# A change to a kernel

A Trainium2 kernel in raw Bass. Each change is traced through the code before it is run; then its result is given, and at the end why.

## The inputs

From the reference program:

~~~python
D_MODEL = 1024
BATCH = 1
SEQ = 256
DEPTH = 2
DEC_BATCH = 1
DEC_SEQ = 512
PAST_LEN = 128
N_MIXERS = 2
N_A_LAYERS = (DEPTH + 1) // 2
N_B_LAYERS = DEPTH // 2
HA = 16
Q_LORA = 384
KV_LORA = 256
DN = 64
DR = 32
DV = 64
ROPE_THETA_A = 10000.0
HB = 16
KVB = 8
HD = 128
ROPE_THETA_B = 10000.0
GRID_W = 64
N_EXPERTS = 16
EXPERT_FF = 1024
EC_CAPACITY_FACTOR = 2
Q_BLOCK = 128
RMS_EPS = 1e-6
kernel_name = "hybrid_mla_axialgqa_ec_moe_encoder"
_drawn_inputs = setup_inputs
def setup_inputs(seed: int = 0) -> dict:
    key = jax.random.key(seed)
    ks = jax.random.split(key, 24)
    def nrm(k, shape, scale):
        return jax.random.normal(k, shape, dtype=jnp.float32) * scale
    def gain(k, shape):
        return 1.0 + 0.01 * jax.random.normal(k, shape, dtype=jnp.float32)
    D = D_MODEL
    return {
        "x_prompt": nrm(ks[0], (BATCH, SEQ, D), 1.0),
        "x_sample": nrm(ks[1], (DEC_BATCH, DEC_SEQ, D), 1.0),
        "g_attn_a": gain(ks[2], (N_A_LAYERS, D)),
        "w_in_a": nrm(ks[3], (N_A_LAYERS, D, Q_LORA + KV_LORA + DR), D ** -0.5),
        "g_q_a": gain(ks[4], (N_A_LAYERS, Q_LORA)),
        "w_uq_a": nrm(ks[5], (N_A_LAYERS, Q_LORA, HA * (DN + DR)), Q_LORA ** -0.5),
        "g_kv_a": gain(ks[6], (N_A_LAYERS, KV_LORA)),
        "w_ukv_a": nrm(ks[7], (N_A_LAYERS, KV_LORA, HA * (DN + DV)), KV_LORA ** -0.5),
        "w_o_a": nrm(ks[8], (N_A_LAYERS, HA * DV, D), (HA * DV) ** -0.5),
        "g_attn_b": gain(ks[9], (N_B_LAYERS, D)),
        "w_qkv_b": nrm(ks[10], (N_B_LAYERS, D, (HB + 2 * KVB) * HD), D ** -0.5),
        "g_qn_b": gain(ks[11], (N_B_LAYERS, HD)),
        "g_kn_b": gain(ks[12], (N_B_LAYERS, HD)),
        "w_o_b": nrm(ks[13], (N_B_LAYERS, HB * HD, D), (HB * HD) ** -0.5),
        "g_ffn": gain(ks[14], (DEPTH, D)),
        "w_router": nrm(ks[15], (DEPTH, D, N_EXPERTS), D ** -0.5),
        "w_gate": nrm(ks[16], (DEPTH, N_EXPERTS, D, EXPERT_FF), D ** -0.5),
        "w_up": nrm(ks[17], (DEPTH, N_EXPERTS, D, EXPERT_FF), D ** -0.5),
        "w_down": nrm(ks[18], (DEPTH, N_EXPERTS, EXPERT_FF, D), EXPERT_FF ** -0.5),
        "g_final": gain(ks[19], (D,)),
    }
def setup_inputs(seed=0):
    import zlib
    import numpy as np
    out = dict(_drawn_inputs(seed))
    spreads = {}
    factors = {'g_attn_a': 7.171,
     'g_q_a': 8.0,
     'g_kv_a': 8.0,
     'g_attn_b': 8.0,
     'g_qn_b': 8.0,
     'g_kn_b': 8.0,
     'g_ffn': 3.274,
     'g_final': 5.678}
    for name, (base, spread) in spreads.items():
        noise = np.random.default_rng([zlib.crc32(name.encode()), seed]).standard_normal(out[name].shape)
        drawn = base * np.exp(spread * noise) if base else spread * noise
        out[name] = jnp.asarray(drawn.astype(out[name].dtype))
    for name, factor in factors.items():
        out[name] = (out[name] * factor).astype(out[name].dtype)
    return out
~~~

## The kernel

This version passes the check below. Parts that the changes do not touch are left out, as marked.

~~~python
from contextlib import ExitStack
import numpy as np
import concourse.bass as bass
from concourse import mybir
F32 = mybir.dt.float32
F32R = mybir.dt.float32r
U32 = mybir.dt.uint32
ALU = mybir.AluOpType
ACT = mybir.ActivationFunctionType
AX = mybir.AxisListType
P = 128
D = 1024
KD = D // P
PROMPT, SAMPLE = 256, 512
N = PROMPT + SAMPLE
TILES = N // P
PROMPT_TILES = PROMPT // P
EPS = 1e-6
HEADS = 16
GROUPS = HEADS // 2
Q_LORA, KV_LORA, DN, DR, DV = 384, 256, 64, 32, 64
KQ, KKV = Q_LORA // P, KV_LORA // P
W_IN = Q_LORA + KV_LORA + DR
ARENA_FREE_A = KD * W_IN + KQ * HEADS * (DN + DR) + KKV * HEADS * (DN + DV)
HD = 128
# ... lines 26 to 33 left out
UNITS = [(0, 0), (0, 1), (2, 0), (4, 0), (2, 1), (4, 1)]
NU = len(UNITS)
SLOTS = 12
SLOT = 2 * D
SPLITS = 4
def keys_of(unit):
    return (0, PROMPT_TILES) if UNITS[unit][0] < PROMPT_TILES else (PROMPT_TILES, TILES - PROMPT_TILES)
def wait(engine, semaphore, count):
    if isinstance(count, int) and count <= 0:
        return
    engine.wait_ge(semaphore, count)
class Space:
    def __init__(self, nc, stack, prefix):
        self.nc, self.stack, self.prefix, self.sems = nc, stack, prefix, []
    def sb(self, name, shape, dtype=F32):
        return self.stack.enter_context(self.nc.sbuf_tensor(self.prefix + name, shape, dtype))
    def psum(self, name, shape, dtype=F32):
        return self.stack.enter_context(self.nc.psum_tensor(self.prefix + "ps_" + name, shape, dtype))
    def sem(self, name):
        self.sems.append(self.nc.alloc_semaphore(self.prefix + name))
        return self.sems[-1]
# ... lines 55 to 57 left out
def token_rows(x_prompt, x_sample, t):
    if t < PROMPT_TILES:
        return x_prompt[0, t * P:(t + 1) * P, :]
    return x_sample[0, (t - PROMPT_TILES) * P:(t - PROMPT_TILES + 1) * P, :]
def row_broadcast(vector):
    return vector.partition_broadcast(P)
class InputNorm:
    def __init__(self, s, x_tile_of, gain_row, xnT, psum, x, xn, junk, gain, xnT_lo=None):
        self.x_tile_of, self.gain_row, self.xnT, self.ps = x_tile_of, gain_row, xnT, psum
# ... lines 67 to 73 stand in the diff
        self.ssq_ready = s.sem("norm_ssq_ready")
        self.mean_ready = s.sem("norm_mean_ready")
        self.rstd_ready = s.sem("norm_rstd_ready")
        self.xn_ready = s.sem("norm_xn_ready")
        self.turned = s.sem("norm_turned")
        self.copied_act = s.sem("norm_copied_act")
        self.copied_dve = s.sem("norm_copied_dve")
    def act_tile(self, act, t):
        act.wait_ge(self.x_landed[t % 2], 16 * (t // 2 + 1))
        wait(act, self.ssq_ready, t)
        act.activation(self.junk, self.x[:, t % 2, :], ACT.Square,
                       accum_out=self.ssq[:, t:t + 1]).then_inc(self.ssq_ready, 1)
    def act_copy(self, act, t):
        act.wait_ge(self.turned, t + 1)
        if self.xnT_lo is None:
            act.activation(self.xnT[:, 0:KD // 2, t * P:(t + 1) * P], self.ps[:, 0, :, :],
                           ACT.Copy).then_inc(self.copied_act, 1)
        else:
            act.activation(self.xnT[:, :, t * P:(t + 1) * P], self.ps[:, :, :, :].rearrange("p b k n -> p (b k) n"),
                           ACT.Copy).then_inc(self.copied_act, 1)
# ... lines 94 to 100 left out
    def dve_tile(self, dve, t):
# ... lines 102 to 105 left out
        wait(dve, self.turned, t - 1)
        dve.scalar_tensor_tensor(out=self.xn[:, t % 2, :], in0=self.x[:, t % 2, :],
                                 scalar=self.rstd[:, t:t + 1], in1=self.gain,
                                 op0=ALU.mult, op1=ALU.mult).then_inc(self.xn_ready, 1)
    def dve_copy(self, dve, t):
        if self.xnT_lo is None:
            dve.wait_ge(self.turned, t + 1)
            dve.tensor_copy(self.xnT[:, KD // 2:KD, t * P:(t + 1) * P],
                            self.ps[:, 1, :, :]).then_inc(self.copied_dve, 1)
        else:
            dve.wait_ge(self.copied_act, t + 1)
            at = slice(t * P, (t + 1) * P)
            dve.tensor_tensor(self.xnT_lo[:, :, at], self.ps[:, :, :, :].rearrange("p b k n -> p (b k) n"),
                              self.xnT[:, :, at], ALU.subtract).then_inc(self.copied_dve, 1)
    def pe_tile(self, pe, t, ident):
        pe.wait_ge(self.xn_ready, t + 1)
        wait(pe, self.copied_act, t)
        wait(pe, self.copied_dve, t)
        for k in range(KD):
# ... lines 125 to 138 stand in the diff
        self.rinv = s.sb("rinv", [P, 2, 2])
        self.scores_done = s.sem("scores_done")
        self.rowmax_done = s.sem("rowmax_done")
        self.negmax_done = s.sem("negmax_done")
        self.exp_done = s.sem("exp_done")
        self.turned = s.sem("probs_turned")
        self.copied_act = s.sem("probs_copied_act")
        self.copied_dve = s.sem("probs_copied_dve")
        self.rinv_done = s.sem("rinv_done")
        self.pv_done = s.sem("pv_done")
        self.out_done = s.sem("out_done")
        self.stored = [s.sem("stored0"), s.sem("stored1")]
    def pe_scores(self, pe, n, unit, qT, kT, q_index, k_index):
        wait(pe, self.exp_done, 2 * n - 2)
        key, nk = keys_of(unit)
        tile, _ = UNITS[unit]
        for j in range(2):
# ... lines 156 to 161 stand in the diff
        for j in range(2):
            pe.wait_ge(self.exp_done, 2 * n + j + 1)
            wait(pe, self.out_done, 2 * n - 1 + j)
            for k in range(nk):
                last = pe.transpose(self.T[:, j, k, :], self.probs[:, unit % 2, j, k * P:(k + 1) * P], ident)
            last.then_inc(self.turned, 1)
    def pe_pv(self, pe, n, unit, v_of):
        key, nk = keys_of(unit)
        for j in range(2):
            pe.wait_ge(self.copied_act if j == 0 else self.copied_dve, n + 1)
            for k in range(nk):
                last = pe.matmul(self.T[:, j, 0, 0:self.dv], self.probsT[:, j, k, :], v_of(key + k),
                                 start=(k == 0), stop=(k == nk - 1))
            last.then_inc(self.pv_done, 1)
    def act_exp(self, act, n, unit):
        _, nk = keys_of(unit)
        act.wait_ge(self.negmax_done, n + 1)
        wait(act, self.turned, 2 * n - 2)
        wait(act, self.rinv_done, n - 1)
        for j in range(2):
            act.activation(self.probs[:, unit % 2, j, 0:nk * P], self.S[:, unit % 2, j, 0:nk * P], ACT.Exp,
                           bias=self.negmax[:, unit % 2, j:j + 1], scale=self.scale,
                           accum_out=self.rowsum[:, unit % 2, j:j + 1]).then_inc(self.exp_done, 1)
    def act_copy(self, act, n, unit):
        _, nk = keys_of(unit)
        act.wait_ge(self.turned, 2 * n + 1)
        wait(act, self.pv_done, 2 * n - 1)
        act.activation(self.probsT[:, 0, 0:nk, :], self.T[:, 0, 0:nk, :], ACT.Copy).then_inc(self.copied_act, 1)
    def dve_max(self, dve, n, unit):
        _, nk = keys_of(unit)
        dve.wait_ge(self.scores_done, n + 1)
# ... lines 193 to 196 left out
        wait(dve, self.exp_done, 2 * n - 2)
        dve.tensor_scalar(self.negmax[:, unit % 2, :], self.rowmax[:, unit % 2, :], -self.scale, None,
                          ALU.mult).then_inc(self.negmax_done, 1)
    def dve_copy(self, dve, n, unit):
        _, nk = keys_of(unit)
        dve.wait_ge(self.turned, 2 * n + 2)
        wait(dve, self.pv_done, 2 * n)
        dve.tensor_copy(self.probsT[:, 1, 0:nk, :], self.T[:, 1, 0:nk, :]).then_inc(self.copied_dve, 1)
    def dve_rinv(self, dve, n, unit):
        dve.wait_ge(self.exp_done, 2 * n + 2)
        wait(dve, self.out_done, 2 * n)
        dve.reciprocal(self.rinv[:, unit % 2, :], self.rowsum[:, unit % 2, :]).then_inc(self.rinv_done, 1)
    def dve_out(self, dve, g, n, unit, slot, first):
        tile, head = UNITS[unit]
# ... lines 211 to 238 left out
def mla_block(nc, io, shared):
    with ExitStack() as stack:
        s = Space(nc, stack, "a_")
        arena = shared.raw.rearrange("p s n -> p (s n)")
        w_in = arena[:, 0:KD * W_IN].rearrange("p (k n) -> p k n", k=KD)
        at = KD * W_IN
        w_uq = arena[:, at:at + KQ * HEADS * (DN + DR)].rearrange("p (k n) -> p k n", k=KQ)
        at += KQ * HEADS * (DN + DR)
        w_ukv = arena[:, at:at + KKV * HEADS * (DN + DV)].rearrange("p (k n) -> p k n", k=KKV)
        w_ukv_heads = arena[:, at:at + KKV * HEADS * (DN + DV)].rearrange("p (k h n) -> p k h n", k=KKV, n=DN + DV)
        xnT = s.sb("xnT", [P, KD, N])
        c_norm = s.sb("c_norm", [P, 2, Q_LORA + KV_LORA])
        c_gain = s.sb("c_gain", [P, Q_LORA + KV_LORA])
        cT = s.sb("cT", [P, KQ + KKV, N])
        squares = s.sb("c_squares", [P, Q_LORA])
# ... lines 254 to 258 left out
        rope_T = s.sb("rope_T", [P, N])
        kr = s.sb("kr", [P, 2, 3, DR])
        qT = s.sb("qT", [DN + DR, 4, N])
        kT = s.sb("kT", [DN + DR, 4, N])
        V = s.sb("V", [P, 2, TILES, 2 * DV])
        stage_q = s.sb("stage_q", [P, 2, KQ, P])
# ... lines 265 to 271 stand in the diff
                         xn=core.probs.rearrange("p b j n -> p b (j n)"),
                         junk=core.probsT[:, :, :, :].rearrange("p j k n -> p (j k n)"),
                         gain=V[:, :, :, :].rearrange("p b t n -> p (b t n)")[:, 0:D])
        c_raw = core.out[:, :, :, :].rearrange("p b t n -> p b (t n)")[:, :, 0:W_IN]
        c_ps = core.S[:, 1, :, :]
        cT_ps = core.T
        w_in_landed, w_uq_landed, w_ukv_landed = s.sem("w_in_landed"), s.sem("w_uq_landed"), s.sem("w_ukv_landed")
        tables_landed = s.sem("tables_landed")
# ... lines 280 to 290 left out
        def _(sp):
# ... lines 292 to 296 left out
            sp.dma_start(c_gain[:, 0:Q_LORA], row_broadcast(io.g_q_a[0])).then_inc(tables_landed, 16)
            sp.dma_start(c_gain[:, Q_LORA:], row_broadcast(io.g_kv_a[0])).then_inc(tables_landed, 16)
            sp.dma_start(rope_tok[:, :, :, :], io.rope_a_tok).then_inc(tables_landed, 16)
            sp.dma_start(rope_T[2 * DR:, :], io.rope_a_T).then_inc(tables_landed, 16)
# ... lines 301 to 307 left out
            for slot in range(2):
                sp.wait_ge(core.stored[slot], 16 * GROUPS // 2)
        @block.gpsimd
        def _(pool):
# ... lines 312 to 321 left out
            def stage(g):
# ... lines 323 to 325 left out
                for h in range(2):
                    wait(pool, piece_done, NU * g - 2 + h)
                    at = (g * 2 + h) * (DN + DR)
# ... lines 329 to 331 left out
                    pool.tensor_copy(stage_q[:, h, :, DN + DR + DR // 2:],
                                     w_uq[:, :, bass.ds(at + DN, DR // 2)]).then_inc(q_staged, 1)
# ... lines 334 to 347 left out
        def _(act):
            def compressed(t):
# ... lines 350 to 353 left out
                act.activation(c_raw[:, t % 2, SAMPLE:], c_ps[:, 1, 0:W_IN - SAMPLE], ACT.Copy).then_inc(c_copied, 1)
# ... lines 355 to 361 left out
            def turned_c(t):
                act.wait_ge(cT_done, t + 1)
                act.activation(cT[:, 0:4, t * P:(t + 1) * P], cT_ps[:, 0, :, :], ACT.Copy)
                act.activation(cT[:, 4:5, t * P:(t + 1) * P], cT_ps[:, 1, 0:1, :], ACT.Copy).then_inc(cT_copied, 1)
            def piece(g, slot, p):
                act.wait_ge(piece_done, NU * g + p + 1)
                if not (isinstance(g, int) and g < 2):
                    act.wait_ge(core.scores_done, NU * g - NU)
                    act.wait_ge(core.pv_done, 2 * NU * g - 2 * NU)
                bank = core.proj[:, p % 2, :]
# ... lines 372 to 413 left out
        def _(dve):
            def compressed(t):
                raw = c_raw[:, t % 2, :]
                if t == 0:
                    dve.wait_ge(tables_landed, 64)
# ... lines 419 to 440 left out
            def piece(g, slot, p):
# ... lines 442 to 444 left out
                head = 0 if p in (0, 3) else 1
                bank = core.proj[:, p % 2, :]
# ... lines 447 to 458 left out
                if not (isinstance(g, int) and g < 2):
                    dve.wait_ge(core.scores_done, NU * g - NU)
# ... lines 461 to 490 left out
        def _(pe):
# ... lines 492 to 511 left out
            def queries(g, h, out, cols):
# ... lines 513 to 516 left out
            def keys(g, out, cols):
# ... lines 518 to 527 left out
            def piece(g, p):
# ... lines 529 to 531 left out
                bank = core.proj[:, p % 2, :]
# ... lines 533 to 547 left out
            def scores(g, slot, unit):
                tile, head = UNITS[unit]
# ... lines 550 to 560 left out
            pe.wait_ge(cT_copied, PROMPT_TILES)
# ... lines 562 to 569 left out
            def step(g, slot, first, last):
                for unit in range(NU):
                    n = g * NU + unit
                    _, head = UNITS[unit]
# ... lines 574 to 577 left out
                    core.pe_pv(pe, n, unit, lambda t: V[:, slot, t, head * DV:(head + 1) * DV])
                    if unit < NU - 2:
                        scores(g, slot, unit + 2)
                    elif not last:
# ... lines 582 to 584 left out
def gqa_block(nc, io, shared):
    with ExitStack() as stack:
        s = Space(nc, stack, "b_")
# ... lines 588 to 613 stand in the diff
                         xn=core.probs.rearrange("p b j n -> p b (j n)"),
# ... lines 615 to 637 stand in the diff
                sp.dma_start(dst[:, :, 3 * HD:],
                             src[:, :, bass.ds(g * HD + (HEADS + KV_HEADS) * HD, HD)]).then_inc(w_landed[h], 16)
# ... lines 640 to 658 stand in the diff
            with sp.Fori(1, GROUPS // 2 - 1) as i:
                step(i * 2, 0)
                step(i * 2 + 1, 1)
            sp.wait_ge(proj_done, NU * GROUPS)
            sp.dma_start(shared.w_o_b, io.w_o_b[0].rearrange("(k p) n -> p k n", p=P)).then_inc(shared.w_o_landed, 16)
            core.store(sp, GROUPS - 2, 0)
            core.store(sp, GROUPS - 1, 1)
            for slot in range(2):
                sp.wait_ge(core.stored[slot], 16 * GROUPS // 2)
        @block.gpsimd
        def _(pool):
            pool.memset(half[:, :], -0.5).then_inc(half_ready, 1)
            pool.wait_ge(half_ready, 1)
            def table(h):
                gain = gains[:, h // 2, :]
                pool.tensor_tensor(tables[:, :, 0, h, :], rope[:, :, 0, :],
                                   gain.unsqueeze(1).to_broadcast([P, TILES, HD]), ALU.mult).then_inc(tables_ready, 1)
                for axis in range(2):
                    for side in range(2):
                        at, other = axis * 64 + side * 32, axis * 64 + (1 - side) * 32
                        pool.tensor_tensor(tables[:, :, 1, h, at:at + 32], rope[:, :, 1, at:at + 32],
                                           gain[:, other:other + 32].unsqueeze(1).to_broadcast([P, TILES, 32]),
                                           ALU.mult).then_inc(tables_ready, 1)
            def tile(m, t):
                pool.wait_ge(mean_ready, m + 1)
                wait(pool, normed_ready, m)
                pool.tensor_tensor(rstd[:, t % 2, :], mean[:, t % 2, :], half[:, :], ALU.pow).then_inc(rstd_ready, 1)
                pool.wait_ge(rstd_ready, m + 1)
                wait(pool, qkT_done, m - 1)
# ... lines 688 to 691 left out
                wait(pool, roped_ready, m)
                pool.tensor_tensor(straight[:, :, :], normed[:, t % 2, :, :], tables[:, t, 0, :, :],
# ... lines 694 to 696 left out
            pool.wait_ge(tables_landed, 48)
# ... lines 698 to 701 left out
            pool.wait_ge(tables_ready, 5 * 3)
            for t in range(TILES):
                tile(t, t)
            with pool.Fori(1, GROUPS) as g:
                for t in range(TILES):
                    tile(g * NU + t, t)
        @block.scalar
        def _(act):
            def split_high(g, slot, h):
# ... lines 711 to 717 stand in the diff
                bank = core.proj[:, t % 2, :].rearrange("p (h n) -> p h n", h=4)
                act.wait_ge(proj_done, m + 1)
                wait(act, normed_ready, m - 1)
                act.activation(raw[:, t % 2, :, :], bank[:, 0:3, :], ACT.Copy).then_inc(raw_ready, 1)
                wait(act, ssq_ready, m)
                act.activation(squares, bank[:, 0:3, :], ACT.Square).then_inc(sq_ready, 1)
                if not (isinstance(g, int) and g < 2):
                    act.wait_ge(core.pv_done, 2 * NU * g - 2 * NU)
                act.activation(V[:, slot, t, :], bank[:, 3, :], ACT.Copy).then_inc(v_ready, 1)
            def turned(g, slot, t, banks):
                m = g * NU + t
                bank = banks[:, t % 2, :].rearrange("p (h n) -> p h n", h=4)
# ... lines 730 to 737 stand in the diff
                if i < TILES:
                    norm.act_copy(act, i)
                if i == 0:
# ... lines 741 to 746 left out
                if i >= 3:
                    turned(0, 0, i - 3, first_turns)
# ... lines 749 to 751 left out
            def step(g, slot, first, last):
                for unit in range(NU):
                    n = g * NU + unit
                    core.act_copy(act, n, unit)
                    if unit == 0:
# ... lines 757 to 759 left out
                        turned(g, slot, TILES - 1, core.proj)
                        continue
                    if not (last and unit == NU - 1):
                        core.act_exp(act, n + 1, (unit + 1) % NU)
# ... lines 764 to 777 stand in the diff
                wait(dve, mean_ready, m - 1)
                dve.tensor_reduce(ssq[:, t % 2, :], squares, AX.X, ALU.add).then_inc(ssq_ready, 1)
                dve.wait_ge(ssq_ready, m + 1)
                wait(dve, rstd_ready, m - 1)
                dve.tensor_scalar(mean[:, t % 2, :], ssq[:, t % 2, :], 1.0 / HD, EPS,
                                  ALU.mult, ALU.add).then_inc(mean_ready, 1)
            def rotate(m, t):
                dve.wait_ge(normed_ready, m + 1)
                wait(dve, roped_ready, m)
                a = normed[:, t % 2, :, :].rearrange("p h (x s n) -> p (h x) s n", x=2, s=2)
                c = crossed[:, :, :].rearrange("p h (x s n) -> p (h x) s n", x=2, s=2)
                sin = tables[:, t, 1, :, :].rearrange("p h (x s n) -> p (h x) s n", x=2, s=2)
                for side in range(2):
                    dve.tensor_tensor(c[:, :, side, :], a[:, :, 1 - side, :], sin[:, :, side, :],
                                      ALU.mult).then_inc(crossed_ready, 1)
                dve.wait_ge(crossed_ready, 2 * m + 2)
# ... lines 794 to 799 stand in the diff
                    norm.dve_tile(dve, i + 1)
                if i < TILES:
                    norm.dve_copy(dve, i)
                if i == 0:
                    split_low(0, 0, 0)
                    split_low(0, 0, 1)
                if 1 <= i <= TILES:
# ... lines 807 to 812 stand in the diff
            core.dve_max(dve, 1, 1)
            def step(g, slot, first, last):
                for unit in range(NU):
# ... lines 816 to 819 left out
                        rotate(g * NU + TILES - 1, TILES - 1)
                    elif not last:
                        rotate(g * NU + NU + unit - 1, unit - 1)
# ... lines 823 to 831 stand in the diff
        def _(pe):
            def project(g, slot, t):
                m = g * NU + t
                if isinstance(g, int) and g == 0:
                    pe.wait_ge(norm.copied_act, t + 1)
# ... lines 837 to 843 stand in the diff
                        pe.wait_ge(w_split, g * 2 + k // HALF_K + 1)
                    pe.matmul(out, xnT[:, k, at], w_hi[:, slot, k, :], start=(k == 0), stop=False)
                    pe.matmul(out, xnT[:, k, at], w_lo[:, slot, k, :], start=False, stop=False)
                    last = pe.matmul(out, xnT_lo[:, k, at], w_hi[:, slot, k, :], start=False, stop=(k == KD - 1))
                last.then_inc(proj_done, 1)
            def turn(g, t, banks):
# ... lines 850 to 856 stand in the diff
                    last = pe.transpose(banks[:, t % 2, h * HD:(h + 1) * HD], normed[:, t % 2, h, :],
                                        shared.ident[:, :])
# ... lines 859 to 867 stand in the diff
                if 1 <= i <= TILES:
# ... lines 869 to 875 stand in the diff
                for unit in range(NU):
                    n = g * NU + unit
                    core.pe_turn(pe, n, unit, shared.ident[:, :])
# ... lines 879 to 881 left out
                    if unit == 0:
                        turn(g, TILES - 1, core.proj)
                    elif not last:
                        turn(g + 1, unit - 1, core.proj)
                    if unit < NU - 2:
                        scores(g, slot, unit + 2)
                    elif not last:
# ... lines 889 to 891 left out
def output_block(nc, io, shared, layer):
    with ExitStack() as stack:
        s = Space(nc, stack, f"o{layer}_")
        o_dram, w_o = (io.o_a, shared.w_o_a) if layer == 0 else (io.o_b, shared.w_o_b)
        KO = o_dram.shape[1] // P
# ... lines 897 to 900 left out
        w_lo = shared.over_raw(nc, f"o{layer}_w_lo", [P, KO, D], SLOTS - KO // 2)
# ... lines 902 to 909 left out
        junk = s.sb("squares", [P, D])
        gain = s.sb("gain", [P, D])
        w_r = s.sb("w_router", [P, KD, EXPERTS])
        ssq, mean, rstd = s.sb("ssq", [P, TILES]), s.sb("mean", [P, TILES]), s.sb("rstd", [P, TILES])
# ... lines 914 to 932 left out
        TILES_OF = [slice(PROMPT_TILES, TILES), slice(0, PROMPT_TILES)]
        COUNT_OF = [SAMPLE_TILES, PROMPT_TILES]
        PLACES_OF = [slice(0, CAP_S), slice(CAP_S, CAP)]
# ... lines 936 to 938 left out
        small_landed, w_high, w_split = s.sem("small_landed"), s.sem("w_high"), s.sem("w_split")
# ... lines 940 to 942 left out
        ssq_ready, half_ready, mean_ready, rstd_ready = s.sem("ssq"), s.sem("half"), s.sem("mean"), s.sem("rstd")
# ... lines 944 to 951 left out
        def w_hi(k):
            return w_hi_own[:, k % KD, :] if k >= KO - KD else w_hi_raw[:, k, :]
        @block.sync
        def _(sp):
# ... lines 956 to 1009 left out
        def _(pool):
            pool.memset(half[:, :], -0.5).then_inc(half_ready, 1)
            pool.wait_ge(half_ready, 1)
            for i in range(TILES):
# ... lines 1014 to 1017 left out
                pool.tensor_tensor(rstd[:, i:i + 1], mean[:, i:i + 1], half[:, :], ALU.pow).then_inc(rstd_ready, 1)
        @block.scalar
        def _(act):
            def split_high(k):
                act.activation(w_hi(k), w_o[:, k, :], ACT.Copy).then_inc(w_high, 1)
            def copy_oT(i):
                for h in range(HALVES):
                    act.wait_ge(oT_done, HALVES * i + h + 1)
                    wait(act, y_done, 2 * i - 2)
                    act.activation(oT_hi[:, i % 2, h * KD:(h + 1) * KD, :],
                                   oT_ps[:, :, :, :].rearrange("p b k n -> p (b k) n"), ACT.Copy).then_inc(oT_high, 1)
# ... lines 1029 to 1053 left out
        def _(dve):
# ... lines 1055 to 1057 left out
            def low_oT(i):
                for h in range(HALVES):
                    at = slice(h * KD, (h + 1) * KD)
# ... lines 1061 to 1086 left out
            def softmax(part):
                at, count, step = TILES_OF[part], COUNT_OF[part], 4 * part
# ... lines 1089 to 1096 left out
            def softmax_end(part):
                at, count, step = TILES_OF[part], COUNT_OF[part], 4 * part
# ... lines 1099 to 1109 left out
            def choose(part, r):
                first = PLACES_OF[part].start + 8 * r
                at, open_ = slice(first, first + 8), work[part][:, :]
# ... lines 1113 to 1118 left out
            def list_choices(part):
                at = PLACES_OF[part]
# ... lines 1121 to 1166 left out
        def _(pe):
# ... lines 1168 to 1175 left out
            def project(i, part):
                if part == 0:
                    pe.wait_ge(oT_split, HALVES * (i + 1))
                for n in range(2):
# ... lines 1180 to 1182 left out
                    for k in range(part * KO // 4, (part + 1) * KO // 4):
                        if i == 0:
                            pe.wait_ge(w_split, k + 1)
                        high, low = oT_hi[:, i % 2, k, :], oT_lo[:, i % 2, k, :]
# ... lines 1187 to 1240 left out
def moe_block(nc, io, shared, layer):
    with ExitStack() as stack:
        s = Space(nc, stack, f"m{layer}_")
        raw = shared.raw
        hi = s.sb("w_hi", [P, SPLITS, 2, D], F32R)
        lo = s.sb("w_lo", [P, SPLITS, 2, D], F32R)
# ... lines 1247 to 1283 left out
        def _(sp):
# ... lines 1285 to 1306 left out
        def _(pool):
# ... lines 1308 to 1342 left out
        def _(act):
            def high(q, split, slot, landed):
# ... lines 1345 to 1348 left out
            def turned(dst, n):
                act.wait_ge(T_done, n)
                act.activation(dst, T_ps[:, :, 0:CAP], ACT.Copy).then_inc(T_hi, 1)
# ... lines 1352 to 1355 left out
            def down_out(e, done):
                act.wait_ge(split_used, done)
                wait(act, scattered, e * 16)
                act.activation(ye[:, :], down_ps[:, :], ACT.Copy,
                               scale=shared.gate_of[:, bass.ds(e, 1)]).then_inc(ye_ready, 1)
# ... lines 1361 to 1383 left out
        def _(dve):
            def low(q, split, slot):
# ... lines 1386 to 1390 left out
            def turned(dst, high_part, n):
                dve.wait_ge(T_hi, n)
                dve.tensor_tensor(dst, T_ps[:, :, 0:CAP], high_part, ALU.subtract).then_inc(T_lo, 1)
# ... lines 1394 to 1410 left out
        def _(pe):
# ... lines 1412 to 1463 left out
def final_block(nc, io, shared):
    with ExitStack() as stack:
# ... lines 1466 to 1469 left out
        ssq, mean, rstd = s.sb("ssq", [P, TILES]), s.sb("mean", [P, TILES]), s.sb("rstd", [P, TILES])
# ... lines 1471 to 1476 left out
        def _(sp):
# ... lines 1478 to 1485 left out
        def _(act):
# ... lines 1487 to 1490 left out
        def _(pool):
# ... lines 1492 to 1500 left out
        def _(dve):
# ... lines 1502 to 1507 left out
class Tensors:
    def __init__(self, t):
        self.x_prompt, self.x_sample, self.g_attn_a = t["x_prompt"], t["x_sample"], t["g_attn_a"]
        self.w_in_a, self.g_q_a, self.w_uq_a = t["w_in_a"], t["g_q_a"], t["w_uq_a"]
        self.g_kv_a, self.w_ukv_a, self.w_o_a = t["g_kv_a"], t["w_ukv_a"], t["w_o_a"]
        self.g_attn_b, self.w_qkv_b, self.g_qn_b = t["g_attn_b"], t["w_qkv_b"], t["g_qn_b"]
        self.g_kn_b, self.w_o_b, self.g_ffn = t["g_kn_b"], t["w_o_b"], t["g_ffn"]
        self.w_router, self.w_gate, self.w_up = t["w_router"], t["w_gate"], t["w_up"]
        self.w_down, self.g_final, self.rope_a_tok = t["w_down"], t["g_final"], t["rope_a_tok"]
        self.rope_a_T, self.rope_b, self.ident = t["rope_a_T"], t["rope_b"], t["ident"]
        self.y_prompt, self.y_sample, self.acc = t["y_prompt"], t["y_sample"], t["acc"]
        self.xn, self.o_a, self.o_b = t["xn"], t["o_a"], t["o_b"]
class Shared:
    def __init__(self, nc, stack, io):
        s = Space(nc, stack, "s_")
        self.io = io
        self.raw = s.sb("raw", [P, SLOTS, SLOT])
        self.raw_at = nc.sbuf_base - SLOTS * SLOT * 4
        self.ident = s.sb("ident", [P, P])
        self.row_of = s.sb("row_of", [CAP, EXPERTS], U32)
        self.gate_of = s.sb("gate_of", [CAP, EXPERTS])
        self.ident_landed = s.sem("ident_landed")
        self.w_o_landed = s.sem("w_o_landed")
        self.lists_ready = s.sem("lists_ready")
        self.landed = [s.sem(f"landed{j}") for j in range(SLOTS)]
        arena = self.raw.rearrange("p s n -> p (s n)")
        self.w_o_a = arena[:, (SLOTS - 4) * SLOT:].rearrange("p (k n) -> p k n", n=D)
        self.w_o_b = arena[:, (SLOTS - 8) * SLOT:].rearrange("p (k n) -> p k n", n=D)
    def over_raw(self, nc, name, shape, first_slot):
        return nc.alloc_sbuf_tensor_at(name, shape, F32R, offset=self.raw_at + first_slot * SLOT * 4)
# ... lines 1538 to 1543 left out
        shared = Shared(nc, stack, io)
# ... lines 1545 to 1551 left out
def rope_constants():
# ... lines 1553 to 1560 left out
    turned = np.concatenate([ca.T, sa.T], 0)
# ... lines 1562 to 1570 left out
def kernel(**inputs):
# ... lines 1572 to 1574 left out
    arrays, io = {}, {}
# ... lines 1576 to 1578 left out
        io[name] = nc.dram_tensor(f"in_{name}", a.shape, mybir.dt.from_np(a.dtype), kind="ExternalInput").ap()
    for name, rows in (("y_prompt", PROMPT), ("y_sample", SAMPLE)):
        io[name] = nc.dram_tensor(f"out_{name}", (1, rows, D), F32, kind="ExternalOutput").ap()
    io["acc"] = nc.dram_tensor("acc", (N, D), F32, kind="Internal").ap()
    io["xn"] = nc.dram_tensor("xn", (N, D), F32, kind="Internal").ap()
    io["o_a"] = nc.dram_tensor("o_a", (N, HEADS * DV), F32, kind="Internal").ap()
    io["o_b"] = nc.dram_tensor("o_b", (N, HEADS * HD), F32, kind="Internal").ap()
# ... lines 1586 to 1588 left out
~~~

## The check

Each version is built for the chip and then run in the instruction-level simulator with its race detector on. The run must end, and the outputs must be finite and agree with the reference within bounds. A version can fail by a data race, a semaphore race, a deadlock, NaN or inf, wrong values, a read of memory that it has not written, or a refusal by the build. The simulator fills memory that was never written with NaN and refuses most reads of bytes that still belong to an earlier tile.

## Change 1, to the kernel above

~~~diff
--- before.py
+++ after.py
@@ -67,7 +67,7 @@
         self.xnT_lo = xnT_lo
         self.x, self.xn, self.junk, self.gain = x, xn, junk, gain
         self.ssq = s.sb("norm_ssq", [P, TILES])
-        self.mean = s.sb("norm_mean", [P, TILES])
+        self.mean = self.ssq
         self.rstd = s.sb("norm_rstd", [P, TILES])
         self.x_landed = [s.sem("norm_x_landed0"), s.sem("norm_x_landed1")]
         self.gain_landed = s.sem("norm_gain_landed")
@@ -125,14 +125,14 @@
             last = pe.transpose(self.ps[:, k // 4, k % 4, :], self.xn[:, t % 2, k * P:(k + 1) * P], ident)
         last.then_inc(self.turned, 1)
 class Core:
-    def __init__(self, s, dk, dv, scale, o_dram, probs):
+    def __init__(self, s, dk, dv, scale, o_dram, probs, probsT, out):
         self.dk, self.dv, self.scale, self.o_dram = dk, dv, scale, o_dram
         self.S = s.psum("scores", [P, 2, 2, SAMPLE])
         self.T = s.psum("probsT", [P, 2, 4, P])
         self.proj = s.psum("projected", [P, 2, SAMPLE])
         self.probs = probs
-        self.probsT = s.sb("probsT_sb", [P, 2, 4, P])
-        self.out = s.sb("out", [P, 2, TILES, 2 * dv])
+        self.probsT = probsT
+        self.out = out
         self.rowmax = s.sb("rowmax", [P, 2, 2])
         self.negmax = s.sb("negmax", [P, 2, 2])
         self.rowsum = s.sb("rowsum", [P, 2, 2])
@@ -156,6 +156,18 @@
             last = pe.matmul(self.S[:, unit % 2, j, 0:nk * P],
                              qT[0:self.dk, q_index, (tile + j) * P:(tile + j + 1) * P],
                              kT[0:self.dk, k_index, key * P:(key + nk) * P], start=True, stop=True)
+        last.then_inc(self.scores_done, 1)
+    def pe_scores_of_parts(self, pe, n, unit, high, low, q_index, k_index):
+        wait(pe, self.exp_done, 2 * n - 2)
+        key, nk = keys_of(unit)
+        tile, _ = UNITS[unit]
+        keys = slice(key * P, (key + nk) * P)
+        for j in range(2):
+            queries, out = slice((tile + j) * P, (tile + j + 1) * P), self.S[:, unit % 2, j, 0:nk * P]
+            pe.matmul(out, high[0:self.dk, q_index, queries], high[0:self.dk, k_index, keys], start=True, stop=False)
+            pe.matmul(out, high[0:self.dk, q_index, queries], low[0:self.dk, k_index, keys], start=False, stop=False)
+            last = pe.matmul(out, low[0:self.dk, q_index, queries], high[0:self.dk, k_index, keys],
+                             start=False, stop=True)
         last.then_inc(self.scores_done, 1)
     def pe_turn(self, pe, n, unit, ident):
         _, nk = keys_of(unit)
@@ -265,7 +277,8 @@
         stage_k = s.sb("stage_k", [P, KKV, P])
         qr = s.sb("qr", [DN + DR, 2, SAMPLE])
         core = Core(s, DN + DR, DV, (DN + DR) ** -0.5, io.o_a.rearrange("(t p) n -> p t n", p=P),
-                    s.sb("probs", [P, 2, 2, SAMPLE]))
+                    s.sb("probs", [P, 2, 2, SAMPLE]), s.sb("probsT_sb", [P, 2, 4, P]),
+                    s.sb("out", [P, 2, TILES, 2 * DV]))
         norm = InputNorm(s, lambda t: token_rows(io.x_prompt, io.x_sample, t), row_broadcast(io.g_attn_a[0]),
                          xnT, core.S[:, 0, :, :].rearrange("p b (k n) -> p b k n", n=P),
                          x=arena[:, ARENA_FREE_A:ARENA_FREE_A + 2 * D].rearrange("p (b n) -> p b n", b=2),
@@ -588,26 +601,33 @@
         arena = shared.raw.rearrange("p s n -> p (s n)")
         W = 4 * HD
         HALF_K = KD // 2
-        w_raw = arena[:, 0:KD * W].rearrange("p (b k n) -> p b k n", b=2, k=HALF_K)
-        w_hi = shared.over_raw(nc, "b_w_hi", [P, 2, KD, W], 4)
-        w_lo = shared.over_raw(nc, "b_w_lo", [P, 2, KD, W], 8)
-        squares = arena[:, KD * W:KD * W + 3 * HD].rearrange("p (h n) -> p h n", h=3)
-        straight = arena[:, KD * W + 3 * HD:KD * W + 6 * HD].rearrange("p (h n) -> p h n", h=3)
-        crossed = arena[:, KD * W + 6 * HD:KD * W + 9 * HD].rearrange("p (h n) -> p h n", h=3)
-        raw = arena[:, KD * W + 9 * HD:KD * W + 15 * HD].rearrange("p (b h n) -> p b h n", b=2, h=3)
-        probs = arena[:, KD * W + 15 * HD:KD * W + 15 * HD + 4 * SAMPLE].rearrange("p (b j n) -> p b j n", b=2, j=2)
+        w_raw = arena[:, 4 * SLOT:8 * SLOT].rearrange("p (b k n) -> p b k n", b=2, k=KD)
+        w_lo = shared.over_raw(nc, "b_w_lo", [P, 2, KD, W], 4)
+        w_hi = shared.over_raw(nc, "b_w_hi", [P, 2, KD, W], 8)
+        rope = arena[:, 6 * SLOT:6 * SLOT + TILES * 2 * HD].rearrange("p (t a n) -> p t a n", a=2, n=HD)
+        gains = arena[:, 7 * SLOT:7 * SLOT + 2 * HD].rearrange("p (g n) -> p g n", g=2)
+        squares = arena[:, 0:3 * HD].rearrange("p (h n) -> p h n", h=3)
+        straight = arena[:, 3 * HD:6 * HD].rearrange("p (h n) -> p h n", h=3)
+        crossed = arena[:, 6 * HD:9 * HD].rearrange("p (h n) -> p h n", h=3)
+        raw = arena[:, 9 * HD:15 * HD].rearrange("p (b h n) -> p b h n", b=2, h=3)
+        at = 15 * HD
+        probs = arena[:, at:at + 4 * SAMPLE].rearrange("p (b j n) -> p b j n", b=2, j=2)
+        at += 4 * SAMPLE
+        probsT = arena[:, at:at + 2 * SAMPLE].rearrange("p (j k n) -> p j k n", j=2, n=P)
+        at += 2 * SAMPLE
+        out_flat = arena[:, at:at + 4 * TILES * HD]
+        at += 4 * TILES * HD
+        ssq, mean, rstd = (arena[:, at + 6 * i:at + 6 * i + 6].rearrange("p (b h) -> p b h", b=2) for i in range(3))
         xnT = s.sb("xnT", [P, KD, N], F32R)
         xnT_lo = s.sb("xnT_lo", [P, KD, N], F32R)
         tables = s.sb("tables", [P, TILES, 2, 3, HD])
         half = s.sb("minus_half", [P, 3])
-        ssq = s.sb("ssq", [P, 2, 3])
-        mean = s.sb("mean", [P, 2, 3])
-        rstd = s.sb("rstd", [P, 2, 3])
         normed = s.sb("normed", [P, 2, 3, HD])
-        qkT = s.sb("qkT", [P, 2, 3, N])
+        qkT_hi = s.sb("qkT_hi", [P, 2, 3, N], F32R)
+        qkT_lo = s.sb("qkT_lo", [P, 2, 3, N], F32R)
         V = s.sb("V", [P, 2, TILES, HD])
-        core = Core(s, HD, HD, HD ** -0.5, io.o_b.rearrange("(t p) n -> p t n", p=P), probs)
-        out_flat = core.out[:, :, :, :].rearrange("p b t n -> p (b t n)")
+        core = Core(s, HD, HD, HD ** -0.5, io.o_b.rearrange("(t p) n -> p t n", p=P), probs, probsT,
+                    out_flat.rearrange("p (b t n) -> p b t n", b=2, t=TILES))
         norm = InputNorm(s, lambda t: io.acc[t * P:(t + 1) * P, :], row_broadcast(io.g_attn_b[0]), xnT,
                          core.S[:, 0, :, :].rearrange("p b (k n) -> p b k n", n=P),
                          x=out_flat[:, 0:2 * D].rearrange("p (b n) -> p b n", b=2),
@@ -615,23 +635,22 @@
                          junk=core.probsT[:, :, :, :].rearrange("p j k n -> p (j k n)"),
                          gain=out_flat[:, 2 * D:3 * D], xnT_lo=xnT_lo)
         first_turns = core.T[:, :, :, :].rearrange("p b k n -> p b (k n)")
-        rope = qkT[:, 1, 0:2, :].rearrange("p h (t a n) -> p (h t) a n", a=2, n=HD)
-        gains = qkT[:, 1, 2, 0:2 * HD].rearrange("p (g n) -> p g n", g=2)
         w_landed = [s.sem("w_landed0"), s.sem("w_landed1")]
         tables_landed, tables_parts, tables_ready = s.sem("tables_landed"), s.sem("tables_parts"), s.sem("tables_ready")
         half_ready, w_high, w_split = s.sem("half_ready"), s.sem("w_high"), s.sem("w_split")
         proj_done, raw_ready, v_ready, sq_ready = s.sem("proj_done"), s.sem("raw_ready"), s.sem("v_ready"), s.sem("sq_ready")
         ssq_ready, mean_ready, rstd_ready = s.sem("ssq_ready"), s.sem("mean_ready"), s.sem("rstd_ready")
         normed_ready, straight_ready, crossed_ready = s.sem("normed_ready"), s.sem("straight_ready"), s.sem("crossed_ready")
-        roped_ready, qkT_done, qkT_copied = s.sem("roped_ready"), s.sem("qkT_done"), s.sem("qkT_copied")
+        roped_ready, qkT_done = s.sem("roped_ready"), s.sem("qkT_done")
+        qkT_high, qkT_split = s.sem("qkT_high"), s.sem("qkT_split")
         block = stack.enter_context(nc.Block())
         @block.sync
         def _(sp):
-            def weights(g, h):
-                if not (isinstance(g, int) and g == 0):
-                    sp.wait_ge(w_split, g * 2 - 1 + h)
+            def weights(g, slot, h):
+                if not (isinstance(g, int) and g < 2):
+                    sp.wait_ge(proj_done, g * NU - NU)
                 src = io.w_qkv_b[0].rearrange("(h k p) n -> h p k n", h=2, p=P)[h]
-                dst = w_raw[:, h]
+                dst = w_raw[:, slot, h * HALF_K:(h + 1) * HALF_K, :]
                 sp.dma_start(dst[:, :, 0:2 * HD], src[:, :, bass.ds(g * 2 * HD, 2 * HD)]).then_inc(w_landed[h], 16)
                 sp.dma_start(dst[:, :, 2 * HD:3 * HD],
                              src[:, :, bass.ds(g * HD + HEADS * HD, HD)]).then_inc(w_landed[h], 16)
@@ -640,19 +659,20 @@
             for t in range(2):
                 sp.dma_start(norm.x[:, t % 2, :], norm.x_tile_of(t)).then_inc(norm.x_landed[t], 16)
             sp.dma_start(norm.gain, norm.gain_row).then_inc(norm.gain_landed, 16)
-            weights(0, 0)
-            weights(0, 1)
-            sp.dma_start(rope[:, :, :, :], io.rope_b).then_inc(tables_landed, 16)
+            weights(0, 0, 0)
+            weights(0, 0, 1)
+            sp.dma_start(rope, io.rope_b).then_inc(tables_landed, 16)
             sp.dma_start(gains[:, 0, :], row_broadcast(io.g_qn_b[0])).then_inc(tables_landed, 16)
             sp.dma_start(gains[:, 1, :], row_broadcast(io.g_kn_b[0])).then_inc(tables_landed, 16)
             for t in range(2, TILES):
                 sp.wait_ge(norm.xn_ready, t - 1)
                 sp.dma_start(norm.x[:, t % 2, :], norm.x_tile_of(t)).then_inc(norm.x_landed[t % 2], 16)
-            weights(1, 0)
-            weights(1, 1)
+            sp.wait_ge(tables_ready, 15)
+            weights(1, 1, 0)
+            weights(1, 1, 1)
             def step(g, slot):
-                weights(g + 2, 0)
-                weights(g + 2, 1)
+                weights(g + 2, slot, 0)
+                weights(g + 2, slot, 1)
                 core.store(sp, g, slot)
             step(0, 0)
             step(1, 1)
@@ -711,7 +731,7 @@
                 act.wait_ge(w_landed[h], g * 48 + 48)
                 if not (isinstance(g, int) and g < 2):
                     act.wait_ge(proj_done, g * NU - NU)
-                act.activation(w_hi[:, slot, h * HALF_K:(h + 1) * HALF_K, :], w_raw[:, h],
+                act.activation(w_hi[:, slot, h * HALF_K:(h + 1) * HALF_K, :], w_raw[:, slot, h * HALF_K:(h + 1) * HALF_K, :],
                                ACT.Copy).then_inc(w_high, 1)
             def projected(g, slot, t):
                 m = g * NU + t
@@ -730,8 +750,8 @@
                 act.wait_ge(qkT_done, m + 1)
                 if not (isinstance(g, int) and g < 2):
                     act.wait_ge(core.scores_done, NU * g - NU)
-                act.activation(qkT[:, slot, :, t * P:(t + 1) * P], bank[:, 0:3, :],
-                               ACT.Copy).then_inc(qkT_copied, 1)
+                act.activation(qkT_hi[:, slot, :, t * P:(t + 1) * P], bank[:, 0:3, :],
+                               ACT.Copy).then_inc(qkT_high, 1)
             norm.act_tile(act, 0)
             norm.act_tile(act, 1)
             for i in range(TILES + 2):
@@ -764,14 +784,15 @@
                     if not last:
                         projected(g + 1, 1 - slot, unit)
                         turned(g + 1, 1 - slot, unit - 1, core.proj)
-                    if unit in (1, 4) and not (isinstance(g, int) and g >= GROUPS - 2):
+                    if unit in (2, 4) and not (isinstance(g, int) and g >= GROUPS - 2):
                         split_high(g + 2, slot, unit // 4)
             loop_groups_but_two(act, step)
         @block.vector
         def _(dve):
             def split_low(g, slot, h):
                 dve.wait_ge(w_high, g * 2 + h + 1)
-                dve.tensor_tensor(w_lo[:, slot, h * HALF_K:(h + 1) * HALF_K, :], w_raw[:, h],
+                dve.tensor_tensor(w_lo[:, slot, h * HALF_K:(h + 1) * HALF_K, :],
+                                  w_raw[:, slot, h * HALF_K:(h + 1) * HALF_K, :],
                                   w_hi[:, slot, h * HALF_K:(h + 1) * HALF_K, :], ALU.subtract).then_inc(w_split, 1)
             def squared(m, t):
                 dve.wait_ge(sq_ready, m + 1)
@@ -794,6 +815,13 @@
                 dve.wait_ge(straight_ready, m + 1)
                 dve.tensor_tensor(normed[:, t % 2, :, :], straight[:, :, :], crossed[:, :, :],
                                   ALU.add).then_inc(roped_ready, 1)
+            def turned(g, slot, t, banks):
+                m = g * NU + t
+                at = slice(t * P, (t + 1) * P)
+                bank = banks[:, t % 2, :].rearrange("p (h n) -> p h n", h=4)
+                dve.wait_ge(qkT_high, m + 1)
+                dve.tensor_tensor(qkT_lo[:, slot, :, at], bank[:, 0:3, :], qkT_hi[:, slot, :, at],
+                                  ALU.subtract).then_inc(qkT_split, 1)
             norm.dve_tile(dve, 0)
             for i in range(TILES + 2):
                 if i + 1 < TILES:
@@ -807,6 +835,8 @@
                     squared(i - 1, i - 1)
                 if 2 <= i < TILES + 1:
                     rotate(i - 2, i - 2)
+                if i >= 3:
+                    turned(0, 0, i - 3, first_turns)
                 if i >= TILES:
                     split_low(1, 1, i - TILES)
             core.dve_max(dve, 0, 0)
@@ -823,9 +853,13 @@
                     if not last:
                         squared(g * NU + NU + unit, unit)
                     core.dve_out(dve, g, n, unit, slot, first or (isinstance(g, int) and g < 2))
+                    if unit == 0:
+                        turned(g, slot, TILES - 1, core.proj)
+                    elif not last:
+                        turned(g + 1, 1 - slot, unit - 1, core.proj)
                     if not (last and unit >= NU - 2):
                         core.dve_max(dve, n + 2, (unit + 2) % NU)
-                    if unit in (1, 4) and not (isinstance(g, int) and g >= GROUPS - 2):
+                    if unit in (2, 4) and not (isinstance(g, int) and g >= GROUPS - 2):
                         split_low(g + 2, slot, unit // 4)
             loop_groups_but_two(dve, step)
         @block.tensor
@@ -837,7 +871,7 @@
                     pe.wait_ge(norm.copied_dve, t + 1)
                     wait(pe, v_ready, m - 1)
                 else:
-                    pe.wait_ge(qkT_copied, m - 1)
+                    pe.wait_ge(qkT_split, m - 1)
                 at, out = slice(t * P, (t + 1) * P), core.proj[:, t % 2, :]
                 for k in range(KD):
                     if t == 0 and k % HALF_K == 0:
@@ -850,7 +884,7 @@
                 m = g * NU + t
                 pe.wait_ge(roped_ready, m + 1)
                 if banks is first_turns:
-                    wait(pe, qkT_copied, m - 1)
+                    wait(pe, qkT_split, m - 1)
                 else:
                     pe.wait_ge(v_ready, m + 1)
                 for h in range(3):
@@ -859,9 +893,9 @@
                 last.then_inc(qkT_done, 1)
             def scores(g, slot, unit):
                 tile, head = UNITS[unit]
-                pe.wait_ge(qkT_copied, g * NU + (2 if tile < PROMPT_TILES else TILES))
-                both = qkT[:, slot, :, :]
-                core.pe_scores(pe, g * NU + unit, unit, both, both, head, 2)
+                pe.wait_ge(qkT_split, g * NU + (2 if tile < PROMPT_TILES else TILES))
+                core.pe_scores_of_parts(pe, g * NU + unit, unit, qkT_hi[:, slot, :, :], qkT_lo[:, slot, :, :],
+                                        head, 2)
             for i in range(TILES + 2):
                 if i < TILES:
                     norm.pe_tile(pe, i, shared.ident[:, :])
@@ -869,7 +903,7 @@
                     project(0, 0, i - 1)
                 if i >= 3:
                     turn(0, i - 3, first_turns)
-            pe.wait_ge(qkT_copied, TILES - 1)
+            pe.wait_ge(qkT_split, TILES - 1)
             scores(0, 0, 0)
             scores(0, 0, 1)
             def step(g, slot, first, last):
~~~

### Trace

1. The diff, hunk by hunk.
- InputNorm: `mean` becomes an alias of `ssq`.
- Core: takes `probsT` and `out` as arguments and gains `pe_scores_of_parts`, three matmuls per bank of `S`.
- mla_block: passes two own tensors.
- gqa buffers: `w_raw` goes to raw slots 4-7 with two group slots, `w_lo` over the same slots 4-7, `w_hi` to 8-11. `rope` and `gains` go to slots 6 and 7; `probs`, `probsT`, `out` and statistics go into slots 0-3. `qkT` becomes `qkT_hi` and `qkT_lo`.
- sp: `weights(g, slot, h)` waits on `proj_done` instead of `w_split`; a `tables_ready` wait is added.
- act: split at units 2 and 4; `qkT_high`.
- dve: a new `turned` increments `qkT_split`; splits at 2 and 4.
- pe: waits renamed to `qkT_split`; scores in parts.

2. Does the alias of `mean` lose data? ACT writes column t of `ssq` through `accum_out`, and GpSimd then reads and rewrites columns. Columns differ per tile, and ACT never revisits one. The lines of `dve_tile` before the `scalar_tensor_tensor` are left out. An elementwise in-place scalar op on one column keeps its value, and nothing printed reads the raw sum again.

3. Arena arithmetic, in words. Slots 0-3 hold 4 * 2048 = 8192. 15*128 = 1920; `probs` 2048 gives 3968; `probsT` 1024 gives 4992; `out` 4*6*128 = 3072 gives 8064; three statistics of 6 give 8082. That is below 8192. `norm.x` takes 2048 and `gain` 1024 of `out_flat`, exactly 3072; `xn` takes 2048 of `probs`; `junk` takes 1024 of `probsT`. `rope` needs 1536 words from slot 6, inside it; `gains` needs 256 in slot 7.

4. SBUF bytes per partition during the gqa block. Raw 98304; `xnT` and `xnT_lo` 49152; `tables` 18432; `normed` 3072; the two `qkT` parts 36864; `V` 6144: sum 211968. `ident` 512, `row_of` 64, `gate_of` 64, `half` 12, `norm_ssq` and `norm_rstd` 48, four Core statistics 64: 212732. Against about 208 KiB it fits by a small margin; rounding each small tensor to 32 bytes gives 212832, still inside. The Trainium skill's SBUF page gives about 208 KiB usable, so the margin is thin; other allocations in left-out lines are not known.

5. Is `w_lo` over `w_raw` safe? Each group slot is KD*W = 4096 words, two raw slots, so `w_lo[:, slot]` lies exactly on `w_raw[:, slot]`. `split_low` reads `w_raw` and writes `w_lo` at the same addresses elementwise, after `dve.wait_ge(w_high, g * 2 + h + 1)`, so ACT's read is finished. Both operands are 4-byte with equal order, and in1 is `w_hi` elsewhere. The next DMA into the slot, for group g, waits `proj_done` >= 6g - 6, which covers all six tiles of group g - 2, the last reader of that `w_lo` slot. For g = 2 that is 6. Memory is ordered.

6. `rope` and `gains` lie under `w_raw[:, 1]`. `sp.wait_ge(tables_ready, 15)` precedes `weights(1, 1, 0)`. `table(h)` increments 1 + 4 = 5 per h, three h: 15. All Pool readers are done, so the overwrite is ordered.

7. The new parts of `qkT`. ACT writes `qkT_hi` from the bank, DVE waits `qkT_high` >= m + 1 and subtracts; one PSUM input and one SBUF input, legal. Output F32R as in `xnT_lo`. The ACT overwrite waits `scores_done` >= 6g - 6, and DVE follows ACT, so `qkT_lo` is covered too. PE `project` waits `qkT_split` >= m - 1, so tile m - 2 of the same bank parity is free of both readers. First trips: m = 6 waits 5, m = 7 waits 6, which is the turn of tile 5 in bank 1. In `first_turns`, `wait(pe, qkT_split, m - 1)` does the same.

8. Is there a cycle in step? DVE at unit 3 runs `rotate` of tile 2, `squared` of 3, `dve_out`, then `turned` of tile 2. PE's `turn` of tile 2 needs `roped_ready` from that earlier `rotate`, and `v_ready`; ACT's `turned` follows `projected(3)`. No wait points backwards. ACT's split for h = 0 sits at unit 2 on both engines. The three score matmuls open with start=True and close with stop=True on one bank, one group at a time.

9. What did the removed wait `sp.wait_ge(w_split, g * 2 - 1 + h)` also order? All groups add to `w_landed[h]`, three DMAs of 16, and `act.wait_ge(w_landed[h], g * 48 + 48)` counts them. The old wait ensured the previous group's half was landed and split before another DMA incremented that semaphore. The DMA page warns that two DMAs in flight on one semaphore can satisfy a wait early, and that completion is not FIFO per issuing engine.

10. Group 1 against group 0: `weights(1, 1, h)` follows `sp.wait_ge(norm.xn_ready, 4)` (t = 5). DVE runs `dve_tile(2)` at i = 1, after `split_low(0, 0, 0)` and `split_low(0, 0, 1)` at i = 0. So xn_ready 4 implies group 0 landed. Ordered.

11. Group g + 2 against g + 1 in the steady state: SP's step(g) follows `core.store` of g - 1. If that store waits for the group's last `dve_out`, as its data require, DVE had by then passed `split_low(g + 1, ...)` at units 2 and 4 of step g - 1. Ordered for g >= 1; the body of `store` is left out.

12. Group 2 against group 1, in step(0, 0): no store stands before it. `weights(2, 0, 0)` waits only `proj_done` >= 6. Tile 5's projection, PE i = 6, needs `copied_dve` 6 (DVE i = 5), `w_split` 2 and `v_ready` >= 4. DVE reaches `split_low(1, 1, 0)` only at i = 6, and `split_low(1, 1, 1)` at i = 7. So `proj_done` 6 does not imply that DVE saw group 1 land. The ACT call `split_high(1, 1, ...)` is left out; only its standing before ACT's i = 5 copy for both halves would restore the order, whereas the DVE half at i >= TILES suggests the same place on ACT.

13. Consequence: `split_high(1, 1, 0)` waits `w_landed[0]` >= 96. From 48, the 48 more can come from group 1's three DMAs mixed with group 2's three. Nothing printed orders group 2's increments after that wait. Destinations differ (slots 6-7 against 4-5), so the semaphore is what is contested; early passing would then read group 1's unlanded bytes.

14. Weighing: memory reuse, banks, tables and the split scores close. The open fault is the `w_landed` count between `weights(1)` and `weights(2)`, which exists on every schedule as a missing order even where timing hides it. A space refusal is a lesser risk because of the thin margin. The forecast is a semaphore race on `w_landed`, met in the gqa prologue, with a pass possible if the left-out ACT lines order it.

Verdict before the run: it fails with a semaphore race (chance of passing: 33 in 100).

### Result

The version failed with a semaphore race.

~~~text
SemaphoreRace: Activation (I-5927) waits for semaphore $137 b_w_landed0 >= 96, which can be met by SP (I-5525) (incremented it to 64), SP (I-5526) (incremented it to 80), SP (I-5527) (incremented it to 96) and also by SP (I-5526) (incremented it to 80), SP (I-5527) (incremented it to 96), SP (I-5532) (incremented it to 112): on hardware the wait may pass after either.
~~~

## Trying a fix

Steps 12 and 13 found this. The wait for 96 is `split_high(1, 1, 0)`. SP's I-5525 to I-5527 are likely group 1's three loads and I-5532 group 2's first, which can stand in for I-5525. The missing line is the `w_split` wait that step 9 names.

~~~diff
--- before.py
+++ after.py
@@ -648,4 +648,6 @@
         def _(sp):
             def weights(g, slot, h):
+                if not (isinstance(g, int) and g == 0):
+                    sp.wait_ge(w_split, g * 2 - 1 + h)
                 if not (isinstance(g, int) and g < 2):
                     sp.wait_ge(proj_done, g * NU - NU)
~~~

Before half h of group g is loaded, `w_split` >= 2g - 1 + h means that DVE has split that half of group g - 1, hence ACT has passed its `w_landed[h]` wait. Group 2 waits for 3 and 4, which the prologue supplies; later counts come one step earlier, so no cycle appears. The `proj_done` wait still guards `w_lo`. Memory is unchanged. The remaining risk is a fault in left-out lines that the first one hid. Chance of passing: 87 in 100.

The patched version passed the check.

The run confirms that the added `w_split` wait cures the fault in this check; the patched version was not run on a chip. Apart from the removal of that wait, no part of the change is taken back. The load of each half of group 2 now waits for group 1's split of the same half. For group 1 the wait repeats the order of step 10, and later it likely repeats what `store` gives. The reading of the instruction numbers as particular loads rests on their order and on left-out lines.

## Why change 1 failed

Two sets of increments must not both be able to meet one wait; that rule comes from the message. Before the change, the removed `w_split` wait kept each half's next transfers behind ACT's wait.

A chip can be harmed too. The Trainium skill's page "DMA: Bandwidth & Descriptors" says that transfers in flight on one semaphore can fill a count early; `split_high` could then read weights that had not landed.

The trace in hindsight. The forecast was right. Step 9 raised the removed wait, and steps 12 and 13 decided it; both hold when recounted.

Step 12 rested on a left-out ACT call; the message settles it, since no order before group 2's transfers was found. Step 11 leaned on the left-out body of `store`, and the patched version no longer depends on it. The thin space margin of step 4, called a lesser risk, is settled for this check: the build went through, and the patched version adds no buffer.

To carry over. When a change replaces the wait before transfers that share a counting semaphore, check that the new wait implies that the previous group's transfers have landed or that the consumer's wait for them has passed, and not only that the destination is free; test the first groups by hand, where the steady state's other waits are missing.
